# A change to a kernel

A Trainium2 kernel in Tile. Each change is traced through the code before it is run; then its result is given, and at the end why.

## The inputs

From the reference program:

~~~python
D_MODEL = 1024
BATCH = 1
SEQ = 512
DEPTH = 2
GRID_W = 64
ROPE_THETA = 10000.0
EPS = 1e-6
Q_BLOCK = 128
MLA_HEADS = 8
MLA_Q_LORA = 256
MLA_KV_LORA = 128
MLA_NOPE = 64
MLA_ROPE = 32
MLA_V = 64
MLA_QK = MLA_NOPE + MLA_ROPE
GQA_HEADS = 8
GQA_KV_HEADS = 2
GQA_HEAD_DIM = 64
POOL_WINDOWS = (2, 4, 8, 16)
POOL_GROUPS = 4
POOL_GROUP = 128
POOL_WIDTH = POOL_GROUPS * POOL_GROUP
N_BRANCH = 3
MLA_OUT = MLA_HEADS * MLA_V
GQA_OUT = GQA_HEADS * GQA_HEAD_DIM
D_FF = 2816
CONV_W = 3
IN_SIZES = (MLA_Q_LORA, MLA_KV_LORA, MLA_ROPE,
            GQA_HEADS * GQA_HEAD_DIM, GQA_KV_HEADS * GQA_HEAD_DIM, GQA_KV_HEADS * GQA_HEAD_DIM,
            POOL_WIDTH, N_BRANCH * D_MODEL)
IN_WIDTH = (MLA_Q_LORA + MLA_KV_LORA + MLA_ROPE
            + (GQA_HEADS + 2 * GQA_KV_HEADS) * GQA_HEAD_DIM
            + POOL_WIDTH + N_BRANCH * D_MODEL)
kernel_name = 'hybrid_mla_gqa_pool_convffn_encoder'
_drawn_inputs = setup_inputs
def setup_inputs(seed: int = 0) -> dict:
    key = jax.random.key(seed)
    ks = jax.random.split(key, 24)
    f32 = jnp.float32
    def dense(k, shape, fan_in):
        return jax.random.normal(k, shape, f32) * (fan_in ** -0.5)
    def gain(k, shape):
        return 1.0 + 0.1 * jax.random.normal(k, shape, f32)
    L = DEPTH
    conv_center = jnp.zeros((CONV_W, 1), f32).at[CONV_W // 2].set(1.0)
    return {
        'x': jax.random.normal(ks[0], (BATCH, SEQ, D_MODEL), f32),
        'attn_norm_g': gain(ks[1], (L, D_MODEL)),
        'w_in': dense(ks[2], (L, D_MODEL, IN_WIDTH), D_MODEL),
        'mla_q_norm_g': gain(ks[3], (L, MLA_Q_LORA)),
        'mla_w_uq': dense(ks[4], (L, MLA_Q_LORA, MLA_HEADS * MLA_QK), MLA_Q_LORA),
        'mla_kv_norm_g': gain(ks[5], (L, MLA_KV_LORA)),
        'mla_w_ukv': dense(ks[6], (L, MLA_KV_LORA, MLA_HEADS * (MLA_NOPE + MLA_V)), MLA_KV_LORA),
        'mla_q_head_g': gain(ks[7], (L, MLA_QK)),
        'mla_k_head_g': gain(ks[8], (L, MLA_QK)),
        'gqa_q_head_g': gain(ks[9], (L, GQA_HEAD_DIM)),
        'gqa_k_head_g': gain(ks[10], (L, GQA_HEAD_DIM)),
        'pool_w': dense(ks[11], (L, POOL_GROUPS, POOL_GROUP, POOL_GROUP), POOL_GROUP),
        'pool_scale': gain(ks[12], (L, POOL_WIDTH)),
        'w_branch_mla': dense(ks[13], (L, MLA_OUT, D_MODEL), MLA_OUT),
        'w_branch_gqa': dense(ks[14], (L, GQA_OUT, D_MODEL), GQA_OUT),
        'w_branch_pool': dense(ks[15], (L, POOL_WIDTH, D_MODEL), POOL_WIDTH),
        'w_out': dense(ks[16], (L, D_MODEL, D_MODEL), D_MODEL),
        'ffn_norm_g': gain(ks[17], (L, D_MODEL)),
        'ffn_w_up': dense(ks[18], (L, D_MODEL, 2 * D_FF), D_MODEL),
        'ffn_conv_w': conv_center[None] + 0.3 * jax.random.normal(ks[19], (L, CONV_W, 2 * D_FF), f32),
        'ffn_conv_b': 0.01 * jax.random.normal(ks[20], (L, 2 * D_FF), f32),
        'ffn_w_down': dense(ks[21], (L, D_FF, D_MODEL), D_FF),
    }
def setup_inputs(seed=0):
    import zlib
    import numpy as np
    out = dict(_drawn_inputs(seed))
    spreads = {}
    factors = {'mla_q_norm_g': 7.654,
     'mla_kv_norm_g': 4.207,
     'mla_q_head_g': 6.963,
     'mla_k_head_g': 6.554,
     'gqa_q_head_g': 8.0,
     'gqa_k_head_g': 8.0,
     'ffn_conv_b': 5.543}
    for name, (base, spread) in spreads.items():
        noise = np.random.default_rng([zlib.crc32(name.encode()), seed]).standard_normal(out[name].shape)
        drawn = base * np.exp(spread * noise) if base else spread * noise
        out[name] = __import__('jax').numpy.asarray(drawn.astype(out[name].dtype))
    for name, factor in factors.items():
        out[name] = (out[name] * factor).astype(out[name].dtype)
    return out
~~~

## The kernel

This version passes the check below. Parts that the changes do not touch are left out, as marked.

~~~python
import heapq
from contextlib import ExitStack
import numpy as np
import concourse.bass as bass
import concourse.tile as tile
from concourse import mybir
from concourse._compat import with_exitstack
F32 = mybir.dt.float32
F32R = mybir.dt.float32r
I32 = mybir.dt.int32
AF = mybir.ActivationFunctionType
ALU = mybir.AluOpType
AX = mybir.AxisListType
PSUM = bass.MemoryType.PSUM
P = 128
T = 512
D = 1024
KC = D // P
L = 2
EPS = 1e-6
GRID_W = 64
D_FF = 2816
FC = D_FF // P
WINDOWS = (2, 4, 8, 16)
SLOT = 512
NSLOT = 47
WIDE = 528
NWIDE = 5
RAW = 3
ALONE = 8
EXTRA = (("q", 2, (2, 5)), ("n", 2, (6, 7)), ("v", 1, (1, 3)))
SOONER = {1: 4 * KC, 0: 7 * KC}
SPARE = KC
LAG = {2: 1, 1: 4, 0: 8}
PRO = 0.47
MID = 5
PRE_A = 16
PRE_B = 8
LA, LAP, LAF = 3, 4, 6
SIZES = (2, 5, 5, 5, 5)
# ... lines 41 to 48 stand in the diff
END = object()
RSQRT_BITS = 1597463007.0
SLACK = 35
PLAN = {"gqa": (-4.2, -1.0, -0.2, -0.3, 0.65, 2.411, 4.57, 32.003),
        "mla": (-6.2, -2.9, -1.0, -0.4, 0.64, 1.678, 1.82, 35.5)}
D_ROW, D_OUT, D_IN, D_LAT = 3.4, 3.2, 4.0, 9.0
D_SUM, D_FIRST = 2.0, (2.4, 2.4, 2.0, 2.4)
D_ISSUE, D_ADD = 0.9, 4.5
REST = 0.4
W_BIAS = 2.54
C_BIAS = 0.2
PRM_AG, PRM_FG, PRM_PS, PRM_CQ, PRM_CKV = 0, 8, 16, 20, 22
PRM_W0 = 23
PRM_W1 = PRM_W0 + 2 * FC
PRM_W2 = PRM_W1 + 2 * FC
PRM_B = PRM_W2 + 2 * FC
PRM_MQ = PRM_B + 2 * FC
NPRM = PRM_MQ + 2
C_ID, C_CG, C_SG, C_CM, C_SM, C_EDGE, C_GRP, C_SEL = 0, 128, 384, 640, 768, 896, 960, 1088
NCST = C_SEL + 16
def _order(br):
    r, lag = [], LAG[br]
    for m in range(KC + lag):
        r += [(k, pos.index(m)) for k, b, pos in EXTRA if b == br and m in pos]
        if m < KC:
            r.append(("g", m))
        if m >= lag:
            r.append(("b", m - lag))
    return r
WIDTHS = {"g": [T, T], "b": [T], "q": [384, 384], "n": [256], "v": [256]}
UNITS = {"g": KC, "b": 4, "q": 4, "n": 2, "v": 2}
def _widths():
    r = [384] * KC + [T] * 8 + [T] * KC + [288] * MID + [T] + [288] * (KC - MID)
    r = [("u" if KC + 3 <= n < KC + 6 else "p", wd) for n, wd in enumerate(r)]
    for br in (2, 1, 0):
        late = []
        for k, m in _order(br):
            added = k in "gb" and br == 0 or br == 1 and (k == "v" or k == "g" and 1 <= m <= 3)
            ws = [("u" if added else "p", wd) for wd in WIDTHS[k]]
            if k in "nv":
                late = ws
            else:
                r += ws[:1] + late + ws[1:]
                late = []
    return r + [("v", T)] * 6 + [("u", T)] * (2 * KC - 6)
def _groups():
    e = np.cumsum(SIZES)
    return [(int(b - n), int(b)) for n, b in zip(SIZES, e)]
def _dealt():
    starts = [len(SPOTS) * (c0 - SIZES[0]) + n for (c0, _), n in zip(_groups(), SKIP)]
    at = [0] * (len(SPOTS) * (FC - SIZES[0]))
    for g in range(1, len(SIZES)):
        a, n = starts[g], starts[g + 1 if g + 1 < len(SIZES) else g] - starts[g]
        units = KC * SIZES[g - 1]
        if not n:
            n = len(at) - a
            units -= KEEP * SIZES[g - 1]
        for s in range(n):
            at[a + s] = units * (s + 1) // n - units * s // n
    return at
def _ffn():
    toks, late, dealt = [], [], iter(_dealt())
    for g, (c0, c1) in enumerate(_groups()):
        for n, c in enumerate(range(c0, c1)):
            if g == 0:
                toks += [("u", c, 0), ("u", c, 1)]
                continue
            for f in FORMS:
                toks.append(("f", c, f))
                if f in SPOTS:
                    k = next(dealt)
                    toks += late[:k]
                    late = late[k:]
        late += [("d", g, m, i) for m in range(KC) for i in range(c1 - c0)]
    return toks + late
def _layer_units():
    r = _widths()
    for n in FETCH:
        r.insert(len(r) - n, ("next",))
    for tok in _ffn():
# ... lines 129 to 168 left out
        self.gen, self.total, self.done = gen, total, 0
# ... lines 170 to 182 left out
class Clock:
    SEM = 0.15
    def __init__(self):
        self.now, self.n, self.heap, self.busy = 0.0, 0, [], False
        self.fin, self.free, self.ready = 0.0, {}, {}
        self.source = self.last = None
    def at(self, dt, fn):
        heapq.heappush(self.heap, (self.now + dt, self.n, fn))
        self.n += 1
    def took(self, engine, cost):
        start = self.now + (0.0 if self.source is None else 0.13 if self.source == engine else self.SEM)
        self.free[engine] = max(start, self.free.get(engine, 0.0)) + cost
        self.last = engine
        self.fin = max(self.fin, self.free[engine])
    def pop(self):
        t, _, fn = heapq.heappop(self.heap)
        keep, self.now = self.now, t
        busy, self.busy = self.busy, True
        self.fin = t
        fn()
        self.busy = busy
        self.now = keep
    def to(self, t):
        if self.busy:
            return
        while self.heap and self.heap[0][0] <= max(t, self.now):
            self.pop()
        self.now = max(t, self.now)
    def done(self, *key):
        self.ready[key] = self.fin + self.SEM
# ... lines 213 to 217 left out
    def has(self, *keys):
        return all(self.ready.get(k, 1e9) <= self.now for k in keys)
    def chain(self, *steps, after=0.2):
        def go(n, source=None):
            if n == len(steps):
                return
            keys, fn = steps[n] if isinstance(steps[n], tuple) else ((), steps[n])
            late = [self.ready.get(k, self.now + 0.5) for k in keys]
            if late and max(late) > self.now:
                self.at(max(late) - self.now, lambda: go(n))
                return
            self.fin, self.source, self.last = self.now, source, None
            fn()
            source, self.source = self.last, None
            self.at(max(0.0, self.fin - self.now), lambda: go(n + 1, source))
        self.at(after, lambda: go(0))
# ... lines 234 to 239 left out
        self.ck, self.eng, self.kind, self.table = ck, eng, kind, 0
# ... lines 241 to 279 left out
def trunk(ctx: ExitStack, tc: tile.TileContext, x, w, prm, gb, cst, out):
    nc = tc.nc
    ctx.enter_context(tc.manual_schedule())
    ck = Clock()
    at, need, done, chain = ck.at, ck.need, ck.done, ck.chain
    V, A, G = Engine(ck, nc.vector, "DVE"), Engine(ck, nc.scalar, "ACT"), Engine(ck, nc.gpsimd, "Pool")
    PE, SY = nc.tensor, nc.sync
# ... lines 287 to 316 left out
    def soonest(*tags):
# ... lines 318 to 320 left out
        return min(tags, key=lambda t: banks[t][0])
    def free(tag):
        heapq.heappush(banks[tag], ck.fin + ck.SEM)
    def f(ap):
        return ap.bitcast(F32)
# ... lines 326 to 332 left out
    def w_dma():
        i = st["dma"]
        t = rawp.tile([P, 1024], F32, tag="raw", name=f"raw{i}") if kinds[i] == 0 else slot("raw")
        SY.dma_start(t[:, :swidth[i]], w[int(soff[i]):int(soff[i + 1])].rearrange("(p c) -> p c", p=P))
# ... lines 337 to 345 left out
    def w_free(i):
# ... lines 347 to 352 left out
        at(ck.fin - ck.now, go)
# ... lines 354 to 357 left out
    def by_transfer(hi, lo, r):
        A.activation(hi, r, AF.Copy)
        A.activation(lo, f(hi), AF.Copy, scale=-1.0)
        ck.free["Pool"] = max(ck.free.get("Pool", 0.0), ck.fin + ck.SEM)
        ck.took("Pool", D_ISSUE)
        nc.gpsimd.dma_start(f(lo), r, accum_op=ALU.add)
        ck.fin += D_ADD
    def w_split():
# ... lines 366 to 377 left out
        ck.fin = ck.now
        if kind == "u":
            by_transfer(hi[:, :wd], lo[:, :wd], r)
        else:
# ... lines 382 to 385 left out
            e = V if j < KC + 3 or kind == "v" else G if wd == 256 else pick(W_BIAS, ck.fin + ck.SEM)
            ck.free[e.kind] = max(ck.free.get(e.kind, 0.0), ck.fin + ck.SEM)
# ... lines 388 to 396 left out
    def w_form(j, form, pi, own=False):
# ... lines 398 to 400 left out
        ck.fin = ck.now
# ... lines 402 to 429 left out
    def pick(bias, t=0.0):
        t = max(t, ck.now)
# ... lines 432 to 444 left out
    def mm(o, lhsT, rhs, start, stop, again=False):
        PE.matmul(o, lhsT=lhsT, rhs=rhs, start=start, stop=stop, skip_group_check=again)
        n = rhs.shape[-1]
        ck.to(ck.now + (n / 2400.0 + 0.0133 if st["ffn"] else max(0.107, n / 2370.0)))
    def turn(o, src):
        PE.transpose(o, src, ident)
        ck.to(ck.now + 0.107)
    def mm3(o, lh, ll, rh, rl, start, stop, again=False):
        mm(o, lh, rh, start, False, again)
        mm(o, lh, rl, False, False, again)
        mm(o, ll, rh, False, stop, again)
# ... lines 456 to 469 left out
        steps = []
# ... lines 471 to 493 left out
    def rsqrt_steps(a, n, key, eng=None):
        if n == 8:
            return [lambda: G.tensor_tensor(a, a, bc(mhalf, [P, 8]), ALU.pow), lambda: done(*key)]
# ... lines 497 to 505 left out
        return [guess, *[lambda to=to: newton(to) for to in (y, y, a)], lambda: done(*key)]
# ... lines 507 to 512 left out
    def norm_finish(gen, out, force=False):
        if gen not in parts or not (force or ck.ready.get(("prt", gen), 1e9) + D_FIRST[gen] <= ck.now):
# ... lines 515 to 517 left out
        mm(s2[:, :16], C[:, C_GRP:C_GRP + P], parts.pop(gen), True, True)
# ... lines 519 to 531 left out
    def copy(out, in_, psum=True, bias=C_BIAS):
# ... lines 533 to 535 left out
        act = max(ck.now, ck.free.get("ACT", 0.0)) + 0.09 + 0.00084 * n
        dve = max(ck.now, ck.free.get("DVE", 0.0)) + 0.07 + (0.00105 if psum else 0.00053) * n
# ... lines 538 to 564 left out
    def layer(l, sq, xsrc):
# ... lines 566 to 571 left out
        at(0.5 if l else 8.0, lambda: SY.dma_start(gt[:, :512], gb[l].partition_broadcast(P)))
# ... lines 573 to 596 left out
        def tok_major(banks, wd, between=None):
            for kc in range(KC):
# ... lines 599 to 602 left out
                if st["use"] <= 2:
                    order = ((HH, wh), (HH, wl), (HL, wh)) if kc == 0 else ((HH, wh), (HL, wh), (HH, wl))
                    for n, (x_, w_) in enumerate(order):
                        for b in range(4):
                            mm(banks[b][:, :wd], x_[:, kc, b * P:b * P + P], w_[:, :wd], kc + n == 0, False)
# ... lines 608 to 653 left out
        def pool_steps(g, acc, tag):
# ... lines 655 to 673 left out
            def mix():
# ... lines 675 to 683 left out
                chain(*tail, after=ck.fin - ck.now)
# ... lines 685 to 697 left out
        def lat_turn():
# ... lines 699 to 703 left out
            def put(b):
                SY.dma_start(d[b], trs[b][:, :384])
                ck.fin = ck.now + (D_OUT if b == 3 else 0.1)
            def get(j):
                to = slot("tf")
                src = d.rearrange("b (i f) (c t) -> c f (b i) t", i=4, t=32)
                for c in range(4):
                    SY.dma_start(to[32 * c:32 * c + 32, :T].rearrange("f (g t) -> f g t", t=32), src[4 * j + c])
                chain(*split(lat[j][0][:, :T], lat[j][1][:, :T], to[:, :T], col(PRM_CQ + j)),
                      lambda: done("latT", l, j), after=D_LAT)
                ck.fin = ck.now + 1.5
# ... lines 715 to 721 left out
        VG, KAB = [], []
# ... lines 723 to 726 left out
        for j in range(2):
            KAB.append((slot("ka", F32R), slot("kb", F32R)))
# ... lines 729 to 736 left out
        def gq_square(b):
# ... lines 738 to 743 left out
            chain(sums, after=ck.fin - ck.now + 0.1)
        def gq_rope(b):
# ... lines 746 to 751 left out
            chain(add, lambda: done("gqr", l, b), after=ck.fin - ck.now)
# ... lines 753 to 782 left out
        def gk_evac():
            for b in range(4):
                A.activation(gkn[:, b * P:b * P + P], kvb[b][:, 0:P], AF.Copy, scale=rtok(b))
            chain(*rope_steps(heads(gk1), heads(gkn), *(
                bc(tabs[1][:, o:o + 256].rearrange("p (b f) -> p b f", b=4)[:, :, None, :], [P, 4, 2, 64])
                for o in (0, 256)), [P, 4, 2, 64], 32, V), lambda: done("gkr", l), after=ck.fin - ck.now)
# ... lines 789 to 799 left out
        def kv_evac(b):
# ... lines 801 to 810 left out
            chain(lo, after=ck.fin - ck.now + 0.1)
        chain(gk_evac, gk_square, gk_sum, *rsqrt_steps(ssr[:, 32:40], 8, ("ssk", l)), ([("gkr", l)], gk_norm))
        chain(*[lambda b=b: kv_evac(b) for b in range(4)], after=2.0)
        def gk_turn():
# ... lines 815 to 817 left out
            def hi():
                for j in range(2):
                    ka, kb = KAB[j]
                    js = slice(64 * j, 64 * j + 64)
                    A.activation(ka[0:64, :T], kT[js], AF.Copy)
                    A.activation(ka[64:128, :T], f(ka[0:64, :T]), AF.Copy)
            def lo():
                for j in range(2):
                    ka, kb = KAB[j]
                    js = slice(64 * j, 64 * j + 64)
                    V.tensor_tensor(kb[0:64, :T], kT[js], f(ka[0:64, :T]), ALU.subtract)
# ... lines 829 to 832 left out
        def gates(br, okey, odst, mode):
# ... lines 834 to 843 left out
            def branch(m):
# ... lines 845 to 860 left out
                def fin():
                    SY.dma_start(XM[:, m, :], xsrc[m])
# ... lines 863 to 867 left out
                else:
                    mh, ml = slot("mgh", F32R), slot("mgl", F32R)
                    merged[m] = (mh, ml)
                    chain(product, add, *split(mh[:, :T], ml[:, :T], XM[:, m, :]), fin)
# ... lines 872 to 1021 left out
        def block_turn(what, h, srcs, n):
# ... lines 1023 to 1029 left out
            def put():
                SY.dma_start(d, tr[:, :P * n])
                ck.fin = ck.now + D_OUT
            def get():
                for j in range(n):
                    SY.dma_start(to[32 * j:32 * j + 32, :T].rearrange("f (i c) -> f i c", i=4),
                                 d.rearrange("(i f) (j c) -> j f i c", i=4, j=n)[j])
                ck.fin = ck.now + D_IN
                if n == 3:
                    G.memset(to[96:128, :T], 1.0 if what == "tk" else 0.0)
                done(what, l, h)
            return turn_blocks, put, get
        def mla_turn(what, h):
            m = (MQ if what == "tq" else MK)[h // 4]
            chain(([("mq" if what == "tq" else "mk", l, h // 4)], lambda: None),
                  *block_turn(what, h, [(0, 4, m[:, :, h % 4, :])], 3), after=0.0)
        def attention(kind, fill, okey, odst):
            gqa = kind == "gqa"
            hs, ot = {}, []
            def key(*k):
                return (kind, l) + k
            def t_q(h):
                if gqa:
                    return t_pair(h) if h % 2 == 0 else None
                s = hs.setdefault(h, {})
                need(("tq", l, h))
                qf = turned.pop(("tq", h))
                qa, qb = s["qa"], s["qb"] = slot("qa", F32R), slot("qb", F32R)
                def lo():
                    G.tensor_tensor(qb[:, :T], qf[:, :T], f(qa[:, :T]), ALU.subtract)
                    done(*key("q", h))
                chain(lambda: A.activation(qf[:, :T], qf[:, :T], AF.Copy, scale=gcol),
                      lambda: A.activation(qa[:, :T], qf[:, :T], AF.Copy), lo, after=0.0)
            def t_pair(h):
                if h:
                    need(("tp", l, h))
                    tp = turned.pop(("tp", h))[:, :T]
                else:
                    tp = ps("mi")
                    for b in range(4):
                        need(("gqn", l, b))
                        turn(tp[:, b * P:b * P + P], gqo[b][:, :P])
                need(("kab", l))
                steps = []
                for i in range(2):
                    s = hs[h + i] = {}
                    s["ka"], s["kb"] = KAB[h // 4]
                    qa, qb = s["qa"], s["qb"] = slot("qa", F32R), slot("qb", F32R)
                    own, other = slice(64 * i, 64 * i + 64), slice(64 - 64 * i, P - 64 * i)
                    def hi(qa=qa, qb=qb, own=own):
                        V.memset(f(qb[64:128, :T]), 0.0)
                        A.activation(qa[own, :T], tp[own], AF.Copy)
                    def lo(i=i, qa=qa, qb=qb, own=own, other=other):
                        (G if h else V).tensor_tensor(qa[other, :T], tp[own], f(qa[own, :T]), ALU.subtract)
                        if i == 1 and h == 0:
                            free("mi")
                        A.activation(qb[0:64, :T], qa[own, :T], AF.Copy)
                        done(*key("q", h + i))
                    steps.append((hi, lo))
                chain(steps[0][0], steps[1][0], steps[0][1], steps[1][1])
            def go_turn(h):
                if not gqa:
                    mla_turn("tq", h)
                    mla_turn("tk", h)
                elif h in (2, 4, 6):
                    chain(([("gqn", l, b) for b in range(4)], lambda: None),
                          *block_turn("tp", h, [(b, 1, gqo[b][:, None, 64 * h:64 * h + P]) for b in range(4)], 4),
                          after=0.0)
            def t_k(h):
                if gqa:
                    return
                s = hs.setdefault(h, {})
                need(("tk", l, h))
                kf = turned.pop(("tk", h))
                ka, kb = s["ka"], s["kb"] = slot("kh", F32R), slot("kl", F32R)
                def hi():
                    A.activation(ka[:, :T], kf[:, :T], AF.Copy)
                    done(*key("kh", h))
                def lo():
                    G.tensor_tensor(kb[:, :T], kf[:, :T], f(ka[:, :T]), ALU.subtract)
                    done(*key("kl", h))
                chain(hi, lo, after=0.0)
            def s_max(h, b):
                s = hs[h]
                need(key("q", h))
                if not gqa:
                    need(key("kh", h))
# ... lines 1117 to 1131 stand in the diff
                if not gqa:
                    need(key("kl", h))
                tag = soonest("ST", "mi")
                sc = ps(tag)
                kb_ = slice(k * P, k * P + P)
                if gqa:
                    mm(sc, s["ka"][:, kb_], s["qa"][:, :T], True, False)
                    mm(sc, s["kb"][:, kb_], s["qb"][:, :T], False, True)
                else:
                    mm(sc, s["kb"][:, kb_], s["qa"][:, :T], True, False)
                    mm(sc, s["ka"][:, kb_], s["qb"][:, :T], False, False)
                    mm(sc, s["ka"][:, kb_], s["qa"][:, :T], False, True)
                ph, pl = slot("ph", F32R), slot("pl", F32R)
                s["p", k] = (ph, pl)
                def ex():
                    A.activation(sc, sc, AF.Exp)
                def hi():
                    copy(ph[:, :T], sc)
                    done(*key("ph", h, k))
                def lo():
                    V.tensor_tensor(pl[:, :T], sc, f(ph[:, :T]), ALU.subtract)
                    done(*key("pl", h, k))
                def rest():
                    if k == 0:
                        s["t"] = slot("vt", F32R)
                        A.activation(s["t"][:, :T], sc, AF.Copy, scale=vals(h, k)[1])
                    else:
                        t = s["t"][:, :T]
                        V.scalar_tensor_tensor(t, sc, vals(h, k)[1], f(t),
                                               ALU.mult, ALU.add)
                    free(tag)
                    if k == 3:
                        done(*key("t", h))
                chain(ex, hi, lo, ([("vg", l, k) if gqa else ("vm", l, k, h // 4)], rest))
            def vals(h, k):
                if gqa:
                    need(("vg", l, k))
                    vh, v0 = VG[k]
                    return vh[:, h // 4, :], v0[:, h // 4:h // 4 + 1]
                need(("vm", l, k, h // 4))
                vh, v0 = VM[k, h // 4]
                return vh[:, h % 4, :], v0[:, h % 4:h % 4 + 1]
            def av_hi(h, k):
                s = hs[h]
                need(key("ph", h, k))
                if k == 0:
                    s["av"] = ps("AV")
                mm(s["av"], vals(h, k)[0], s["p", k][0][:, :T], k == 0, False)
            def av_lo(h, k):
                s = hs[h]
                need(key("pl", h, k))
                mm(s["av"], vals(h, k)[0], s.pop(("p", k))[1][:, :T], False, False)
            def av_rest(h):
                s = hs[h]
                need(key("t", h))
                mm(s["av"], unit, s["t"][:, :T], False, True)
                o_out(h)
            def o_out(h):
                s = hs.pop(h)
                if h % 2 == 0:
                    ot[:] = [slot("oraw"), slot("osum")]
                raw, sums = ot
                js = slice(64 * (h % 2), 64 * (h % 2) + 64)
                def in_order(o, src):
                    if not gqa or h > 1:
                        o = o.rearrange("p (b i t) -> p i b t", b=4, i=4)
                        src = src.rearrange("p (i b t) -> p i b t", b=4, i=4)
                    A.activation(o, src, AF.Copy)
                def copies():
                    in_order(sums[js, :T], s["av"][64:128])
                    in_order(raw[js, :T], s["av"][0:64])
                    free("AV")
                def add():
                    if h == 7:
                        V.scalar_tensor_tensor(raw[:, :T], sums[:, :T], keep, raw[:, :T], ALU.mult, ALU.add)
                        return
                    for j in (0, 64):
                        G.memset(sums[j:j + 1, :T], 0.0)
                    G.tensor_tensor(raw[:, :T], raw[:, :T], sums[:, :T], ALU.add)
                steps = [copies]
# ... lines 1212 to 1227 left out
            for h in range(8):
                p0 = 4.0 * (h - 1)
                plan += [(p0 + tq, t_q, (h,)), (p0 + tk, t_k, (h,))]
                if h > gqa:
# ... lines 1232 to 1236 left out
            plan.sort(key=lambda z: z[0])
            def stretch(p):
                return p if p > 0 else PRO * p
            def waits(fn, h, k=None):
                if fn is go_turn:
                    return [], None
                if fn is t_q:
                    if gqa and h == 0:
                        return [("gqn", l, b) for b in range(4)], "mi"
                    return [] if gqa and h % 2 else [("tp" if gqa else "tq", l, h)], None
                if fn is t_k:
                    return [("tk", l, h)] * (not gqa), None
                if fn is s_max:
                    return [key("q", h)] + [key("kh", h)] * (not gqa), "S"
                if fn is probs:
                    return [key("m", h), key("q", h)] + [key("kl", h)] * (not gqa), ("ST", "mi")
                if fn is av_hi:
                    return [key("ph", h, k)], "AV" if k == 0 else None
                return [key("t", h)] if fn is av_rest else [key("pl", h, k)], None
            def waiting(fn, *args):
                keys, tag = waits(fn, *args)
                tags = (tag,) if isinstance(tag, str) else tag or ()
                return not ck.has(*keys) or bool(tags) and not any(banks[t] and banks[t][0] <= ck.now for t in tags)
            f0, first = fill.done, plan[0][0]
            for pos, fn, args in plan:
                spare = SPARE if gqa and not (args[0] == 7 and fn in (av_hi, av_lo, av_rest)) else 0
# ... lines 1263 to 1272 left out
        def beside(now, br):
            yield from now
# ... lines 1275 to 1292 left out
        attention("gqa", fa, "og", ogqa)
# ... lines 1294 to 1347 left out
        fin = {}
# ... lines 1349 to 1382 left out
        def plain(c, part):
# ... lines 1384 to 1391 left out
            for i, _ in enumerate(feat_major(acc, G2)):
                norm_finish(G2, fin, n == 2 and i == 6)
            u = slot("u")
            def scale():
                V.tensor_tensor(u[:, :T], acc, fin["rbc"][:, :T], ALU.mult)
# ... lines 1397 to 1399 left out
        def product(c, name):
# ... lines 1401 to 1422 left out
            def aside(dst, key, tag=None):
                def go():
# ... lines 1425 to 1427 left out
                    done(key, l, c)
# ... lines 1429 to 1435 left out
            def scale(t):
                return [([("rbc", G2)], lambda: V.tensor_tensor(t[:, :T], t[:, :T], fin["rbc"][:, :T], ALU.mult))]
# ... lines 1438 to 1458 left out
        def out_half(n):
            ts = slice(256 * n, 256 * n + 256)
            V.tensor_tensor(XM[:, KC - 1, ts], two[n][:, :256], XM[:, KC - 1, ts], ALU.add)
            (SY, nc.scalar)[n].dma_start(out[KC - 1][:, ts], XM[:, KC - 1, ts])
        def down(g, m, i):
# ... lines 1464 to 1493 left out
            def resid():
                V.tensor_tensor(XM[:, m, :], acc, XM[:, m, :], ALU.add)
                free(tag)
                if ends:
                    SY.dma_start(out[m] if last else xsp[m], XM[:, m, :])
# ... lines 1499 to 1526 left out
    for kc in range(KC):
        SY.dma_start(XM[:, kc, :], x[kc])
        w_dma()
    SY.dma_start(C, cst)
    SY.dma_start(prms[0][:, PRM_W0:], prm[0][:, PRM_W0:])
    for l in range(1, L):
        SY.dma_start(prms[l], prm[l])
# ... lines 1534 to 1674 left out
~~~

## The check

Each version is built for the chip and then run in the instruction-level simulator with its race detector on. The run must end, and the outputs must be finite and agree with the reference within bounds. A version can fail by a data race, a semaphore race, a deadlock, NaN or inf, wrong values, a read of memory that it has not written, or a refusal by the build. The simulator fills memory that was never written with NaN and refuses most reads of bytes that still belong to an earlier tile. Tile gives a tile its slot at its first write; tiles of one tag take their slots in the order in which the code first writes them, while other ready work may be reordered; a deadlock over slots is found when the kernel is built. The race detector takes semaphore waits and drains, with what follows from them, as order. Queue order serves between TensorE's matmuls and transposes, except in the row-tile case below; on another engine it does not order a compute instruction's write after an earlier compute instruction's read, whatever the distance. It also counts as data races, when nothing orders them, two engines on one PSUM bank and 32-partition quadrant, reads included; two matmuls from different row tiles of one tiling mode into one bank and quadrant; and two Pool instructions in which different Q7 cores both read or both write the same 16 partitions, the cores being counted from each operand's start partition. A wait on an engine's compute instruction covers its earlier compute instructions. Most reads of SBUF or PSUM bytes last written under another tensor's name are refused, padding included.

## Change 1, to the kernel above

~~~diff
--- before.py
+++ after.py
@@ -41,8 +41,8 @@
 PLACE = ((0, 1), (2, 3, 4, 5), (0, 1), (2, 3, 4, 5), (0, 1))
 KEEP = 3
 FORMS = ("11", "12", "1", "22", "2", "4", "3")
-SPOTS = ("22", "2", "4")
-SKIP = (0, 3, 3, 3, 3)
+SPOTS = ("1", "2")
+SKIP = (0, 2, 2, 2, 2)
 FETCH = (30, 26, 22, 18)
 NEXT = 8
 EARLY = {0: (0,), 1: (1, 2), 2: (3,), 3: (4,), 4: (5,), 5: (6,)}
@@ -1117,15 +1117,17 @@
                 if b == 0:
                     s["nm"] = small("nm", [P, 4], F32R)
                 sc = ps("S")
-                mm(sc, s["qa"][:, b:T:4], s["ka"][:, :T], True, True)
+                mm(sc, s["qa"][:, b * P:b * P + P], s["ka"][:, :T], True, True)
                 def red():
                     V.tensor_reduce(s["nm"][:, b:b + 1], sc, AX.X, ALU.max, negate=True)
                     free("S")
                 def row():
-                    nc.scalar.dma_start(f((s["qb"][64:65] if gqa else s["qa"][96:97])[:, :T]), f(s["nm"]))
-                    ck.fin = ck.now + D_ROW
-                    done(*key("m", h))
-                chain(red, *[row] * (b == 3))
+                    (SY, SY, SY, nc.scalar)[b].dma_start(
+                        f((s["qb"][64:65] if gqa else s["qa"][96:97])[:, b * P:b * P + P]), f(s["nm"][:, b:b + 1]))
+                    if b == 3:
+                        ck.fin = ck.now + D_ROW
+                        done(*key("m", h))
+                chain(red, row)
             def probs(h, k):
                 s = hs[h]
                 need(key("m", h), key("q", h))
~~~

### Trace

1. The hunks.
 - Constants: `SPOTS` goes from three forms to `("1", "2")`, and `SKIP` from 3 to 2 for groups 1 to 4. These feed `_dealt` and `_ffn`, so they move the `("d", g, m, i)` tokens among the `("f", c, form)` tokens. No shape or tag changes in the printed text.
 - `s_max` matmul: the stationary operand goes from `qa[:, b:T:4]` to `qa[:, b * P:b * P + P]`. The bank tag is still `S`.
 - `row`: one DMA of all of `nm` [128, 4] on the scalar queue becomes four DMAs of `nm[:, b:b+1]` into 128 columns of row 64 of `qb` (gqa) or row 96 of `qa` (mla). Three go on SY, the last on scalar. `done(*key("m", h))` stays at b = 3.

2. Does `_dealt` still produce a consistent list? `_groups()` gives (0,2), (2,7), (7,12), (12,17), (17,22). With two spots, `starts` is [-4, 2, 12, 22, 32], and `at` has 2 * 20 = 40 entries.
 - g = 1: a = 2, n = 10, units = 16, filling entries 2 to 11.
 - g = 2: a = 12, n = 10, units = 40, four per entry.
 - g = 3: a = 22, n = 10, units = 40.
 - g = 4: the difference is 0, so n = 40 - 32 = 8 and units = 40 - 15 = 25. Entries 32 to 39 are filled, and the last index is 39.

 `_ffn` calls `next(dealt)` twice for each of 20 chunks, 40 times, so the iterator neither runs out nor keeps a remainder.

3. Can a down token come out before its group has been produced, or be lost? `late` is extended with group g's tokens only after all of that group's chunks, and it is taken from the front. In group 1, entries 0 and 1 (chunk 2) are 0. Entry 2 (chunk 3, after `"1"`) is 16*1//10 = 1, which takes ("d", 0, 0, 0). Entries 10 and 11 belong to chunk 7, the first of group 2, and finish the 16 tokens of group 0. Entry 12 (chunk 8) begins group 1's 40. At the end 15 tokens remain and `return toks + late` appends them. Each token appears once, so the sums over m and i are complete.

4. How far does the first down move relative to the last product? Three spots with skip 3 left one whole chunk without downs; two spots with skip 2 do the same. The first spot of the next chunk is now after `"1"` instead of after `"22"`, one form sooner. Ten forms (seven of the skipped chunk, then `11`, `12`, `1`) still lie between the end of the last product's form list and the first down of its group.
 The bodies that take PSUM banks inside `product` and `down` are left out, so a bank held open at the new spot after `"1"` cannot be followed. Old spots could also break a run of five `i` values (40 tokens over 15 entries gives 2 or 3), so open down sums between forms are not new with four at a time.

5. Do the weights follow the new order? `_layer_units` loops `for tok in _ffn()`, so the unit list is built from the same tokens. The remainder of that loop is left out. No printed constant counts the spots apart from `SKIP`, changed with them. The `FETCH` insertions count from the end of `r` before the loop, from `_widths()`, which the change does not touch.

6. Is the query permutation still right? Before, column b of `nm` held queries 4p + b, and the flat [128, 4] read in order p, b wrote query 4p + b to column 4p + b. Now partition p of the bank for b is query 128b + p, `red` puts its negated maximum in `nm[p, b]`, and the DMA sends the 128 values to columns 128b + p.
 For b = 0 that is columns 0 to 127, for b = 2 columns 256 to 383, for b = 3 columns 384 to 511. All 512 are covered once. `probs` uses `qa[:, :T]` and `qb[:, :T]` in the same column order, so each query receives its own maximum.

7. Does an early row DMA spoil a later maximum? In mla the `s_max` matmul reads all partitions of `qa`, row 96 included, and the key tile holds 1.0 there by `G.memset(to[96:128, :T], 1.0 if what == "tk" else 0.0)`. A value -max already in row 96 would shift the score. The DMA for b = 0 writes columns 0 to 127; the matmul for b = 1 reads columns 128 to 255. The bytes are disjoint. With the old stride-4 slice they would have met; the new slice avoids that.
 The matmul of the same b reads row 96 before the DMA writes it: the chain is matmul, then `tensor_reduce` out of `sc`, then the DMA that reads its result. The wait on the reduction carries the matmul's completion.

8. The gqa destination is `qb[64:65]`. `V.memset(f(qb[64:128, :T]), 0.0)` writes it first, and `s_max` does `need(key("q", h))`, which is set in `lo` after the memset is issued. Tile sees the write overlap and orders the DMA after it. `A.activation(qb[0:64, :T], ...)` touches other partitions. The `s_max` matmul does not read `qb`.

9. `nm` itself: DVE may write column 1 while the DMA reads column 0. These are different 4-byte columns of each partition, so no bytes are shared. Is any column read before it is written? `row` for b follows `red` for b in `chain(red, row)`, so each DMA reads only its own written column. The tile's first write (b = 0) and last read (b = 3) keep their places, so its slot is held over the same span.

10. Is every row DMA issued before `probs` reads? `done(*key("m", h))` runs in the b = 3 row. The reductions go through the DVE's modelled queue in order b = 0 to 3, and each row follows its own reduction's finish, so rows 0 to 2 are issued first. The DMAs run on two queues and, as the Trainium skill's DMA page says, nothing orders DMAs across the engines by queue alone. The clock's `D_ROW` is only a model. The real order is Tile's: the matmul reads bytes written by four DMAs and gets a wait for each completion.

11. Could SY block itself? Its row DMAs wait for a DVE reduction, delaying later weight loads on that queue. The reduction depends on a matmul and operands issued earlier, under `tc.manual_schedule()`; the new edges point backwards in issue order, so by themselves, slots apart, they close no cycle. Slots apart, this costs time only.

12. Operand legality: the source is [128, 1] and the destination [1, 128], both 128 four-byte elements, with an F32 bitcast on both sides, so there is no cast on an HWDGE queue. Both partition dims come from dim 0, and the destination is within T = 512. The stationary slice is now unit step with 128 columns. One scattered word per partition is slow but allowed.

13. Weighing: the riskiest new access is the DMA into row 96 of `qa` while later `s_max` matmuls still read that row; the slice `qa[:, b * P:b * P + P]` closes it. The remaining doubt is the unprinted bank and slot handling at the new spot after `"1"`, where a build-time deadlock would show first. The forecast is a pass.

Verdict before the run: it passes the check (chance of passing: 80 in 100).

### Result

The version passed the check. It also gave the right result on a Trainium2 chip.

## Why change 1 passed

A near version was refused by the build:

~~~text
ValueError: I-1348: neuron-cc cannot compile the DMA traced at kernel.py:1125. Its destination access pattern on qb_153_1248 is [[1, 128], [128, 4], [1, 1]] ([step, count] in elements, after Bass reshaped it to match the other side), starting at element 32768. Dim 0 has a step of 1, but dim 0 on SB visits partitions, which are 512 elements apart in this tensor. To stay inside one partition, make that partition dim 0 with a count of 1 and put the steps in later dims, for example tile[p : p + 1, :].rearrange("o (a b) -> o a b", b=...). To visit several partitions, step a multiple of 512 elements, or issue one DMA for each step of dim 0.
[cut]
~~~

From that version to this one:

~~~diff
--- before.py
+++ after.py
@@ -42,6 +42,6 @@
 KEEP = 3
 FORMS = ("11", "12", "1", "22", "2", "4", "3")
-SPOTS = ("22", "2", "4")
-SKIP = (0, 3, 3, 3, 3)
+SPOTS = ("1", "2")
+SKIP = (0, 2, 2, 2, 2)
 FETCH = (30, 26, 22, 18)
 NEXT = 8
@@ -1123,8 +1123,10 @@
                     free("S")
                 def row():
-                    nc.scalar.dma_start(f((s["qb"][64:65] if gqa else s["qa"][96:97])[:, :T].rearrange("o (b p) -> (o p) b", b=4)), f(s["nm"]))
-                    ck.fin = ck.now + D_ROW
-                    done(*key("m", h))
-                chain(red, *[row] * (b == 3))
+                    (SY, SY, SY, nc.scalar)[b].dma_start(
+                        f((s["qb"][64:65] if gqa else s["qa"][96:97])[:, b * P:b * P + P]), f(s["nm"][:, b:b + 1]))
+                    if b == 3:
+                        ck.fin = ck.now + D_ROW
+                        done(*key("m", h))
+                chain(red, row)
             def probs(h, k):
                 s = hs[h]
~~~

`s_max` now takes 128 consecutive queries per matmul, `qa[:, b * P:b * P + P]`, so query 128b + p has its negated maximum in `nm[p, b]`. The values must land at column 128b + p of one partition row. The old slice `b:T:4` put query 4p + b there, so one DMA of all of `nm` in plain order filled the row.

The near version kept one DMA and permuted the destination with `rearrange("o (b p) -> (o p) b", b=4)`. Its dim 0 then has step 1 and count 128 on `qb_153_1248`, whose partitions are 512 elements apart. The build refused it with I-1348. Element 32768 is 64 * 512, row 64.

The rule, from the message and the SBUF and DMA pages, is that an SBUF operand's partitions come from dim 0 alone. Here `[64:65]` or `[96:97]` stays dim 0 with count 1, and `b * P:b * P + P` is a contiguous run along the row. The source `nm[:, b:b + 1]` has partitions in dim 0, and both sides hold 128 elements.

Three of the row DMAs can now go out before the later matmuls of that head. In mla those read row 96 of `qa`, but only in their own columns, so no bytes meet. `probs` comes after all four rows.

The trace in hindsight. The forecast was right. Step 12 decided it, since it tests dim 0 of the destination, which is where the near version was refused; steps 6 and 7 give the column map and the disjoint columns of row 96. One step is false. Step 3 says "At the end 15 tokens remain"; 55 remain, the 15 of group 3 plus the 40 of group 4 that `late` gains after the last chunk, and all are appended. Step 4's "one whole chunk without downs" holds only for the downs of the group just finished: chunks 7, 12 and 17 still take the last downs of the group before that one, as step 3 shows for chunk 7. The other recounted numbers hold: 40 entries, 16 and 40 units, 25 dealt in the last 8 entries, ten forms. Steps 4 and 5 rested on left-out lines of `product`, `down` and `_layer_units`, and step 11 on a short argument about issue order. The pass settles the open doubt over banks and slots for this build.

To carry over. When a change regroups values so that one DMA must scatter them along a single SBUF row, check that dim 0 of the SBUF side is still a partition step, and that the early pieces miss the columns later matmuls read.
